# mLSTM decay-weight by value product moved to split float32r operands, with resized token-scratch slots

A Trainium2 kernel in Tile, reviewed for correctness before it was run.

## The reference

~~~python
import jax, jax.numpy as jnp
from jax import lax
import numpy as np
D_MODEL = 1024
BATCH = 1
SEQ = 512
DEPTH = 1
PLE_DIM = 256
ML_HEADS = 4
ML_DQK = 128
ML_DV = 256
ML_CONV = 4
ML_CHUNK = 64
SW_Q_HEADS = 16
SW_KV_HEADS = 4
SW_HEAD_DIM = 64
SW_WINDOW = 128
D_FF = 4 * D_MODEL
EPS = 1e-6
ML_QK_W = ML_HEADS * ML_DQK
ML_V_W = ML_HEADS * ML_DV
SW_Q_W = SW_Q_HEADS * SW_HEAD_DIM
SW_KV_W = SW_KV_HEADS * SW_HEAD_DIM
SPLIT_SIZES = (2 * ML_QK_W, ML_V_W, ML_V_W, 2 * ML_HEADS, SW_Q_W, SW_KV_W, SW_KV_W, D_MODEL, D_MODEL)
N_IN = sum(SPLIT_SIZES)
kernel_name = "hybrid_mlstm_swa_sink_parallel_block"
def rmsnorm(x, g):
    xf = x.astype(jnp.float32)
    xf = xf * lax.rsqrt(jnp.mean(xf * xf, axis=-1, keepdims=True) + EPS)
    return xf.astype(x.dtype) * g.astype(x.dtype)
def causal_depthwise_conv(x, w):
    c = x.shape[-1]
    return lax.conv_general_dilated(
        x, w.astype(x.dtype)[:, None, :], window_strides=(1,), padding=((ML_CONV - 1, 0),),
        dimension_numbers=("NWC", "WIO", "NWC"), feature_group_count=c)
def mlstm_chunkwise(q, k, v, ig, lf):
    B, S = q.shape[:2]
    L = ML_CHUNK
    nc = S // L
    def to_chunks(t):
        t = t.astype(jnp.float32).reshape((B, nc, L) + t.shape[2:])
        return jnp.moveaxis(jnp.moveaxis(t, 1, 0), 3, 2)
    xs = (to_chunks(q), to_chunks(k), to_chunks(v), to_chunks(ig), to_chunks(lf))
    causal = jnp.tril(jnp.ones((L, L), dtype=bool))
    def step(carry, chunk):
        C, n, m = carry
        qc, kc, vc, ic, fc = chunk
        b = jnp.cumsum(fc, axis=-1)
        log_d = jnp.where(causal, b[..., :, None] - b[..., None, :] + ic[..., None, :], -jnp.inf)
        inter = b + m[..., None]
        m_t = jnp.maximum(inter, jnp.max(log_d, axis=-1))
        scores = jnp.einsum("bhtk,bhsk->bhts", qc, kc) * jnp.exp(log_d - m_t[..., None])
        w_inter = jnp.exp(inter - m_t)
        num = (w_inter[..., None] * jnp.einsum("bhvk,bhtk->bhtv", C, qc)
               + jnp.einsum("bhts,bhsv->bhtv", scores, vc))
        den = w_inter * jnp.einsum("bhk,bhtk->bht", n, qc) + jnp.sum(scores, axis=-1)
        h = num / jnp.maximum(jnp.abs(den), jnp.exp(-m_t))[..., None]
        b_last = b[..., -1]
        log_w = b_last[..., None] - b + ic
        m_new = jnp.maximum(b_last + m, jnp.max(log_w, axis=-1))
        w = jnp.exp(log_w - m_new[..., None])
        decay = jnp.exp(b_last + m - m_new)
        C_new = decay[..., None, None] * C + jnp.einsum("bhs,bhsv,bhsk->bhvk", w, vc, kc)
        n_new = decay[..., None] * n + jnp.einsum("bhs,bhsk->bhk", w, kc)
        return (C_new, n_new, m_new), h
    H, dk, dv = q.shape[2], q.shape[3], v.shape[3]
    init = (jnp.zeros((B, H, dv, dk), jnp.float32), jnp.zeros((B, H, dk), jnp.float32),
            jnp.zeros((B, H), jnp.float32))
    _, h = lax.scan(step, init, xs)
    h = jnp.moveaxis(jnp.moveaxis(h, 2, 3), 0, 1)
    return h.reshape(B, S, H, dv)
def swa_with_sinks(q, k, v, sinks):
    B, S = q.shape[:2]
    W = SW_WINDOW
    nb = S // W
    G = SW_Q_HEADS // SW_KV_HEADS
    qb = q.reshape(B, nb, W, SW_KV_HEADS, G, SW_HEAD_DIM)
    def band(t):
        tb = t.reshape(B, nb, W, SW_KV_HEADS, SW_HEAD_DIM)
        prev = jnp.pad(tb, ((0, 0), (1, 0), (0, 0), (0, 0), (0, 0)))[:, :-1]
        return jnp.concatenate([prev, tb], axis=2)
    kb, vb = band(k), band(v)
    logits = jnp.einsum("bnqhgd,bnkhd->bnhgqk", qb, kb).astype(jnp.float32) * (SW_HEAD_DIM ** -0.5)
    qi = jnp.arange(W)[:, None]
    ki = jnp.arange(2 * W)[None, :]
    diff = qi + W - ki
    band_mask = (diff >= 0) & (diff < W)
    valid = band_mask[None] & ((jnp.arange(nb)[:, None, None] > 0) | (ki >= W)[None])
    logits = jnp.where(valid[None, :, None, None], logits, -jnp.inf)
    sink = sinks.astype(jnp.float32).reshape(SW_KV_HEADS, G)[None, None, :, :, None, None]
    m = jnp.maximum(jnp.max(logits, axis=-1, keepdims=True), sink)
    pexp = jnp.exp(logits - m)
    probs = pexp / (jnp.sum(pexp, axis=-1, keepdims=True) + jnp.exp(sink - m))
    out = jnp.einsum("bnhgqk,bnkhd->bnqhgd", probs.astype(v.dtype), vb)
    return out.reshape(B, S, SW_Q_W)
def setup_inputs(seed: int = 0) -> dict:
    key = jax.random.key(seed)
    ks = jax.random.split(key, 20)
    f32 = jnp.float32
    nrm = lambda k, shape, s: jax.random.normal(k, shape, f32) * s
    gain = lambda k, shape: 1.0 + 0.05 * jax.random.normal(k, shape, f32)
    b_if = jnp.concatenate([
        0.1 * jax.random.normal(ks[3], (DEPTH, ML_HEADS), f32),
        3.0 + 0.5 * jax.random.normal(ks[4], (DEPTH, ML_HEADS), f32),
    ], axis=-1)
    return {
        "x": jax.random.normal(ks[0], (BATCH, SEQ, D_MODEL), f32),
        "p": jax.random.normal(ks[1], (DEPTH, BATCH, SEQ, PLE_DIM), f32),
        "norm_mix_g": gain(ks[2], (DEPTH, D_MODEL)),
        "w_in": nrm(ks[5], (DEPTH, D_MODEL, N_IN), D_MODEL ** -0.5),
        "conv_qk": nrm(ks[6], (DEPTH, ML_CONV, 2 * ML_QK_W), ML_CONV ** -0.5),
        "b_if": b_if,
        "mlstm_norm_g": gain(ks[7], (DEPTH, ML_V_W)),
        "sinks": nrm(ks[8], (DEPTH, SW_Q_HEADS), 0.5),
        "w_branch_a": nrm(ks[9], (DEPTH, ML_V_W, D_MODEL), ML_V_W ** -0.5),
        "w_branch_b": nrm(ks[10], (DEPTH, SW_Q_W, D_MODEL), SW_Q_W ** -0.5),
        "w_out": nrm(ks[11], (DEPTH, D_MODEL, D_MODEL), D_MODEL ** -0.5),
        "norm_mlp_g": gain(ks[12], (DEPTH, D_MODEL)),
        "w_up": nrm(ks[13], (DEPTH, D_MODEL, D_FF), D_MODEL ** -0.5),
        "w_down": nrm(ks[14], (DEPTH, D_FF, D_MODEL), D_FF ** -0.5),
        "norm_ple_g": gain(ks[15], (DEPTH, D_MODEL)),
        "w_ple_gate": nrm(ks[16], (DEPTH, D_MODEL, D_MODEL), D_MODEL ** -0.5),
        "w_ple_proj": nrm(ks[17], (DEPTH, PLE_DIM, D_MODEL), PLE_DIM ** -0.5),
        "final_norm_g": gain(ks[18], (D_MODEL,)),
    }
def reference(x, p, norm_mix_g, w_in, conv_qk, b_if, mlstm_norm_g, sinks, w_branch_a, w_branch_b,
              w_out, norm_mlp_g, w_up, w_down, norm_ple_g, w_ple_gate, w_ple_proj, final_norm_g):
    B, S, _ = x.shape
    split_idx = [int(v) for v in np.cumsum(SPLIT_SIZES)[:-1]]
    for i in range(DEPTH):
        h = rmsnorm(x, norm_mix_g[i])
        proj = h @ w_in[i]
        qk_ml, v_ml, o_ml, if_pre, q_sw, k_sw, v_sw, g_a, g_b = jnp.split(proj, split_idx, axis=-1)
        qk_ml = jax.nn.silu(causal_depthwise_conv(qk_ml, conv_qk[i]))
        q_ml, k_ml = jnp.split(qk_ml, 2, axis=-1)
        q_ml = q_ml.reshape(B, S, ML_HEADS, ML_DQK) * (ML_DQK ** -0.5)
        k_ml = k_ml.reshape(B, S, ML_HEADS, ML_DQK)
        gates = (if_pre + b_if[i].astype(if_pre.dtype)).astype(jnp.float32)
        ig = gates[..., :ML_HEADS]
        lf = jax.nn.log_sigmoid(gates[..., ML_HEADS:])
        h_ml = mlstm_chunkwise(q_ml, k_ml, v_ml.reshape(B, S, ML_HEADS, ML_DV), ig, lf)
        h_ml = h_ml * lax.rsqrt(jnp.mean(h_ml * h_ml, axis=-1, keepdims=True) + EPS)
        h_ml = h_ml.reshape(B, S, ML_V_W).astype(x.dtype) * mlstm_norm_g[i].astype(x.dtype)
        y_a = jax.nn.sigmoid(o_ml) * h_ml
        y_b = swa_with_sinks(q_sw.reshape(B, S, SW_Q_HEADS, SW_HEAD_DIM),
                             k_sw.reshape(B, S, SW_KV_HEADS, SW_HEAD_DIM),
                             v_sw.reshape(B, S, SW_KV_HEADS, SW_HEAD_DIM), sinks[i])
        merged = jax.nn.sigmoid(g_a) * (y_a @ w_branch_a[i]) + jax.nn.sigmoid(g_b) * (y_b @ w_branch_b[i])
        x = x + merged @ w_out[i]
        u = rmsnorm(x, norm_mlp_g[i]) @ w_up[i]
        x = x + jnp.square(jax.nn.relu(u)) @ w_down[i]
        gate = jax.nn.sigmoid(rmsnorm(x, norm_ple_g[i]) @ w_ple_gate[i])
        x = x + gate * (p[i].astype(x.dtype) @ w_ple_proj[i])
    return rmsnorm(x, final_norm_g)
_drawn_inputs = setup_inputs
def setup_inputs(seed=0):
    import zlib
    import numpy as np
    out = dict(_drawn_inputs(seed))
    spreads = {}
    factors = {'mlstm_norm_g': 3.946, 'sinks': 24.968, 'norm_ple_g': 26.211}
    for name, (base, spread) in spreads.items():
        noise = np.random.default_rng([zlib.crc32(name.encode()), seed]).standard_normal(out[name].shape)
        drawn = base * np.exp(spread * noise) if base else spread * noise
        out[name] = __import__('jax').numpy.asarray(drawn.astype(out[name].dtype))
    for name, factor in factors.items():
        out[name] = (out[name] * factor).astype(out[name].dtype)
    return out
~~~

## The kernel before

This version passed the check below.

Parts that the change does not touch are left out, as marked.

~~~python
from contextlib import ExitStack
import numpy as np
import concourse.bass as bass
import concourse.tile as tile
from concourse import mybir
from concourse._compat import with_exitstack
from concourse.masks import make_identity
F32 = mybir.dt.float32
F32R = mybir.dt.float32r
AF = mybir.ActivationFunctionType
ALU = mybir.AluOpType
AX = mybir.AxisListType
P = 128
S = 512
D = 1024
NT = S // P
KT = D // P
EPS = 1e-6
NEG = -1e30
NH = 4
DV = 256
DFF = 4096
PLE = 256
NACT = 34
WB = 4
WRB = 4
LOOK = 2
LMB = 4
@with_exitstack
def block_kernel(
    ctx: ExitStack,
    tc: tile.TileContext,
    x: bass.AP,
    p: bass.AP,
    w_qkml: bass.AP,
    w_vml: bass.AP,
    w_o: bass.AP,
    w_vsif: bass.AP,
    w_qsw: bass.AP,
    w_ksw: bass.AP,
    w_ga: bass.AP,
    w_gb: bass.AP,
    w_a: bass.AP,
    w_b: bass.AP,
    w_out: bass.AP,
    w_up: bass.AP,
    w_down: bass.AP,
    w_pg: bass.AP,
    w_pp: bass.AP,
    g_mix: bass.AP,
    g_ml: bass.AP,
    g_mlp: bass.AP,
    g_ple: bass.AP,
    g_fin: bass.AP,
    conv: bass.AP,
    b_if: bass.AP,
    sinks: bass.AP,
    out: bass.AP,
):
    nc = tc.nc
    V, A, G, T = nc.vector, nc.scalar, nc.gpsimd, nc.tensor
    def pool(stack, name, **kw):
        return stack.enter_context(tc.tile_pool(name=name, bufs=1, reuse_waits="tile", **kw))
    PSUM = bass.MemoryType.PSUM
    st_s, st_a, st_p = ctx.enter_context(ExitStack()), ctx.enter_context(ExitStack()), ctx.enter_context(ExitStack())
    cp = pool(ctx, "cp")
    wp = pool(ctx, "wp")
    bp = pool(ctx, "bp")
    ap = pool(st_a, "ap")
    c1 = pool(st_s, "c1", side="right")
    sp = pool(st_s, "sp", side="right")
    pp = pool(st_p, "pp", space=PSUM)
    n_names = [0]
    def nm(s):
        n_names[0] += 1
        return f"{s}_{n_names[0]}"
    def ps_g():
        return pp.tile([P, 512], F32, tag="g", bufs=2, name=nm("psg"))
    def ps_t():
        return pp.tile([P, 512], F32, tag="t", bufs=2, name=nm("pst"))
    def ps_a():
        return pp.tile([P, 1024], F32, tag="a", bufs=2, name=nm("psa"))
    def four_a():
        a0, a1 = ps_a(), ps_a()
        return [a0[:, :512], a0[:, 512:], a1[:, :512], a1[:, 512:]]
    def act_f(n="f"):
        return ap.tile([P, 512], F32, tag="act", bufs=NACT, name=nm(n))
    def act_r(n="r"):
        return ap.tile([P, 512], F32R, tag="act", bufs=NACT, name=nm(n))
    def act_hl(n="s"):
        return [act_r(n), act_r(n)]
    def big_hl(n):
        hl = [bp.tile([P, KT, 512], F32R, tag="big", bufs=2, name=nm(n)) for _ in range(2)]
        return hl, [[t[:, k, :] for t in hl] for k in range(KT)]
    def tk(n):
        return sp.tile([P, NH * (DV + 1)], F32, tag="tk", bufs=4, name=nm(n))
    def tok_scratch(n="lm"):
        return sp.tile([P, D], F32, tag="lm", bufs=LMB, name=nm(n))
    def small(n, w, bufs=4):
        return cp.tile([P, w], F32, tag=f"{n}{w}", bufs=bufs, name=nm(n))
    def r32(t):
        return t.bitcast(F32)
    def split(dst, src, scale=None):
        if scale is None:
            done = A.copy(dst[0], src)
            V.tensor_sub(dst[1], src, r32(dst[0]))
            return done.ins
        else:
            A.activation(dst[0], src, AF.Copy, scale=scale)
            V.scalar_tensor_tensor(dst[1], src, scale, r32(dst[0]), ALU.mult, ALU.subtract)
    def load_raw(src, n):
        raw = wp.tile([P, 1024], F32, tag="wr", bufs=WRB, name=nm("wr"))
        nc.sync.dma_start(out=raw[:, :n], in_=src)
        return raw
    def load_w(src, n, dims, raw=None):
        if raw is None:
            raw = load_raw(src, n)
        parts = [wp.tile([P, 1024], F32R, tag=t, bufs=WB, name=nm(t))[:, :n] for t in ("wh", "wl")]
        split(parts, raw[:, :n])
        return [q.rearrange("p (k c) -> p k c", k=dims) for q in parts]
    def pairs(a, b):
        return [(a[0], b[0]), (a[0], b[1]), (a[1], b[0])]
    last_mm = [None]
    def chain(ps, ops, first, last, parts=False):
        for i, (l, r) in enumerate(ops):
            last_mm[0] = T.matmul(ps, l, r, start=first and i == 0, stop=last and i == len(ops) - 1, skip_group_check=parts)
    def quads(src, tags):
        t = []
        for i in range(len(tags)):
            if tags[i] == "wr":
                raw = wp.tile([P, 1024], F32, tag="wr", bufs=WRB, name=nm("wr"))[:, :1024]
            else:
                raw = sp.tile([P, 1024], F32, tag=tags[i], bufs=LMB if tags[i] == "lm" else 2, name=nm("wq"))
            nc.sync.dma_start(out=raw, in_=src[i])
            t.append(raw)
        return t
    def mm_T(ps, w, acts, first=True, last=True):
        ops = []
        for k in range(len(acts)):
            ops += pairs([q[:, k, :] for q in w], acts[k])
        chain(ps, ops, first, last)
    def mm_tok(ps, w, acts, m, first=True, last=True):
        ops = []
        for k in range(len(acts)):
            ops += pairs([q[:, m * P : (m + 1) * P] for q in acts[k]], [q[:, k, :] for q in w])
        chain(ps, ops, first, last)
    nc.scalar.preload_act_table_set("sqrt_and_others")
    ident = cp.tile([P, P], F32, name="ident")
    make_identity(nc, ident)
    ones = cp.tile([P, P], F32, name="ones")
    V.memset(ones, 1.0)
    eps_t = cp.tile([P, 1], F32, name="eps_t")
    V.memset(eps_t, EPS)
    zeros4 = c1.tile([4, P], F32, name="zeros4")
    V.memset(zeros4, 0.0)
    band = c1.tile([P, 2 * P], F32, name="band")
    G.memset(band, 0.0)
    G.affine_select(out=band, in_=band, pattern=[[1, 2 * P]], compare_op=ALU.is_gt, fill=NEG, base=0, channel_multiplier=-1)
    G.affine_select(out=band, in_=band, pattern=[[-1, 2 * P]], compare_op=ALU.is_ge, fill=NEG, base=P, channel_multiplier=1)
    tri = c1.tile([P, P], F32, name="tri")
    G.memset(tri, 0.0)
    G.affine_select(out=tri, in_=tri, pattern=[[1, P]], compare_op=ALU.is_ge, fill=NEG, base=0, channel_multiplier=-1)
    def cols(src, n, name, pool=cp):
        t = pool.tile([P, n], F32, name=name)
        nc.sync.dma_start(out=t, in_=src)
        return t
    xt = [tk("xt")[:, :D] for _ in range(NT)]
    def load_x(m, n=1):
        for c in range(n):
            o = slice(c * D // n, (c + 1) * D // n)
            nc.sync.dma_start(out=xt[m][:, o], in_=x[m * P : (m + 1) * P, o])
    grow = tok_scratch("grow")
    V.memset(grow, 0.0)
    nc.sync.dma_start(out=grow[:1, :], in_=g_mix)
    load_x(0, 2)
    vsif = [(0, 3), (3, 3), (6, 2)]
    wv = [load_raw(w_vsif[0, :, k0 * 264 : (k0 + n) * 264], n * 264) for k0, n in vsif]
    load_x(1)
    load_x(2)
    load_x(3)
    bif = c1.tile([P, 8], F32, name="bif")
    nc.sync.dma_start(out=bif, in_=b_if.broadcast_to([P, 8]))
    idle = ps_a()
    def stir(n):
        for i in range(n):
            tc.keep_in_program_order(T.matmul(idle[:, :P], ones, ones, start=True, stop=True))
    stir(9)
    gmix = ps_a()
    for c in range(2):
        T.matmul(gmix[:, c * 512 : (c + 1) * 512], ones, grow[:, c * 512 : (c + 1) * 512], start=True, stop=True)
    stir(4)
    def rstd_of(ss, n):
        w = ss.shape[1]
        sd = small("sd", w)
        A.activation(sd, ss, AF.Sqrt, bias=eps_t, scale=1.0 / n)
        rs = small("rs", w, 5)
        V.reciprocal(rs, sd)
        return rs
    xns = []
    def norm(m):
        xn = tok_scratch("xn")
        ss = small("ss", 1)
        A.activation(xn, xt[m], AF.Square, accum_out=ss)
        rs = rstd_of(ss, D)
        for c in range(2):
            o = slice(c * 512, (c + 1) * 512)
            V.scalar_tensor_tensor(xn[:, o], xt[m][:, o], rs, gmix[:, o], ALU.mult, ALU.mult)
        xns.append(xn)
    vs = []
    gt = c1.tile([P, NT, 8], F32, name="gt")
    h2, hT = big_hl("h")
    hf = []
    def turn(m):
        wide = ps_a() if m == NT - 1 else None
        for kq in range(2):
            ps = wide[:, kq * 512 : (kq + 1) * 512] if wide is not None else ps_t()
            for k in range(4):
                T.transpose(ps[:, k * P : (k + 1) * P], xns[m][:, kq * 512 + k * P : kq * 512 + (k + 1) * P], ident)
            done = split(
                [t[:, 4 * kq : 4 * kq + 4, m * P : (m + 1) * P] for t in h2],
                ps.rearrange("p (k c) -> p k c", k=4),
            )
        return done
    def values(m):
# ... lines 225 to 227 left out
        t = sp.tile([P, 256], F32, tag="vs", bufs=4, name=nm("vs"))
        A.copy(t, ps[:, :256])
        vs.append(t)
        return V.tensor_add(gt[:, m, :], ps[:, 256:264], bif)
    norm(0)
    turn(0)
    wv = [load_w(None, n * 264, n, raw) for (_, n), raw in zip(vsif, wv)]
    norm(1)
    values(0)
# ... lines 237 to 249 left out
    HALF = [slice(0, 64), slice(64, 128)]
    kk, kl = [], []
    for i in range(2):
        ps = proj_T(w_ksw, i, ps_t)
        both = [act_r("kk"), act_r("kk")]
        low = [act_r("kl"), act_r("kl")]
        for ab in range(2):
            s, o = HALF[ab], HALF[1 - ab]
# ... lines 258 to 260 left out
            nc.sync.dma_start(out=r32(low[ab])[o, :], in_=r32(low[ab])[s, :])
        kk.append(both)
        kl.append(low)
    gml = cols(g_ml, KT, "gml", c1)
    gmlp = cols(g_mlp, KT, "gmlp")
    gple = cols(g_ple, KT, "gple")
    cw = cols(conv, KT * 4, "cw", c1)
    sink = c1.tile([P, 16], F32, name="sink")
    nc.sync.dma_start(out=sink, in_=sinks.broadcast_to([P, 16]))
    dp = pool(ctx, "dp", space=bass.MemoryType.DRAM)
    god = [dp.tile([P, 2, 512], F32, name=nm("god")) for _ in range(4)]
# ... lines 272 to 303 left out
    rrd = dp.tile([4, 512], F32, name="rrd")
# ... lines 305 to 315 left out
    def h_part(tok, par):
        o = 0 if tok == 2 else 256
        return [[t[:, 2 * k + par - 1, o : o + 256] for t in h2] for k in range(4)]
    def hf_part(tok, par):
        return [hf[t + (2 if tok == 1 else 0)].rearrange("p (k two) c -> p k two c", two=2)[:, :, par - 1, :] for t in range(2)]
    with tc.issue_after(gate_in.ins):
        for m in range(NT):
            hf.append(tk("hf")[:, :D].rearrange("p (k c) -> p k c", k=KT))
            hi, lo = [r32(t[:, :, m * P : (m + 1) * P]) for t in h2]
            V.tensor_add(hf[m], hi, lo)
    A11, A12, A22 = h_part(1, 1), h_part(1, 2), h_part(2, 2)
    def h_sum(name, a, b, op):
        t = sp.tile([P, 4, 256], F32, tag="pT", bufs=2, name=nm(name))
# ... lines 329 to 332 left out
    def h_split(t):
        f = []
        for kh in range(2):
            hl = [q.rearrange("p (k c) -> p k c", k=2) for q in act_hl("hS")]
            split(hl, t[:, 2 * kh : 2 * kh + 2, :])
            f += [[q[:, k, :] for q in hl] for k in range(2)]
        return f
# ... lines 340 to 357 left out
    gc = c1.tile([P, NT * NT + NT, 4], F32, name="gc")
    for t in range(NT):
        V.tensor_copy(gc[:, t * NT : t * NT + t + 1, :], pgc[:, t * NT * 4 : (t * NT + t + 1) * 4].rearrange("p (a b) -> p a b", b=4))
    V.tensor_copy(gc[:, NT * NT :, :], pgc[:, NT * NT * 4 : (NT * NT + NT) * 4].rearrange("p (a b) -> p a b", b=4))
    for i in range(5, 8):
        o_proj(i)
    vm = []
    for m in range(NT):
        t = tk("vm").rearrange("p (h d) -> p h d", h=NH)
        G.memset(t[:, :, DV : DV + 1], 1.0)
        vm.append(t)
    def seven(form, prod, X, Y, Z, b, post):
        b11, b12, b21, b22 = b
        n = range(len(b11))
        for i in n:
            prod(X, A11, form(b11[i]), i, True)
        post("p1", X)
        for i in n:
            V.tensor_sub(b12[i], b22[i], b12[i])
            V.tensor_add(b11[i], b12[i], b11[i])
        for i in n:
            prod(X, A12, form(b21[i]), i, False, True)
        post("c11", X)
        for i in n:
            V.tensor_sub(b21[i], b21[i], b11[i])
            prod(Z, S2, form(b11[i]), i, True)
            V.tensor_sub(b11[i], b22[i], b11[i])
        post("t21", Z)
        for i in n:
            prod(Z, S1, form(b11[i]), i, False)
        post("t22", Z)
        for i in n:
            prod(Y, S3, form(b12[i]), i, True)
        post("c22", Y)
        for i in n:
            prod(Z, S4, form(b22[i]), i, False, True)
        post("c12", Z)
        for i in n:
            prod(Y, A22, form(b21[i]), i, False, True)
        post("c21", Y)
    def vml():
        raws = quads(w_vml, ["wr", "wr", "lm", "lm", "wr", "wr", "lm", "lm"])
        a, b = ps_a(), ps_a()
        X, Y, Z = [a[:, :512], a[:, 512:]], [b[:, :512], b[:, 512:]], [ps_g(), ps_g()]
        keep = {}
        def prod(ps, f, w, kh, first, last=False):
            for t in range(2):
                ops = []
                for k in range(2):
                    ops += pairs([h[:, t * P : (t + 1) * P] for h in f[2 * kh + k]], [h[:, k, :] for h in w])
                chain(ps[t], ops, first and kh == 0, last and kh == 1, True)
        def post(what, ps):
            for t in range(2):
                if what[0] == "c":
                    half, nh = int(what[1]), int(what[2]) - 1
                    o = vm[t + (2 if half == 1 else 0)][:, 2 * nh : 2 * nh + 2, :DV]
                    src = ps[t].rearrange("p (h d) -> p h d", h=2)
                if what == "p1":
                    keep["p1", t] = act_f("p1")
                    A.copy(keep["p1", t], ps[t])
                elif what == "c11":
                    A.copy(o, src)
                elif what[0] == "t":
                    keep[what, t] = act_f(what)
                    V.tensor_add(keep[what, t], ps[t], keep["p1", t])
                else:
                    k = keep["p1" if what == "c12" else "t" + what[1:], t]
                    V.tensor_add(o, src, k.rearrange("p (h d) -> p h d", h=2))
        seven(lambda r: load_w(None, 1024, 2, r), prod, X, Y, Z, [raws[2 * i : 2 * i + 2] for i in range(4)], post)
    vml()
    def gate_proj(wd):
        out_d = [None] * 4
        for j in range(2):
            raws = quads(wd[4 * j : 4 * j + 4], ["wr"] * 4 if j == 0 else ["pT"] * 2 + ["wr"] * 2)
            a, b = ps_a(), ps_a()
            two = lambda t: t.rearrange("p (n c) -> p n c", n=2)[:, :, :256]
            X, Y, Z = two(a), two(b), [ps_g()[:, :256], ps_g()[:, :256]]
            keep = {}
            res = [sp.tile([P, 2, 512], F32, tag="lm", bufs=LMB, name=nm("gr")) for _ in range(2)]
            def prod(ps, f, w, _, first, last=False):
                for t in range(2):
                    ops = []
                    for k in range(4):
                        ops += pairs([h[:, k, t * P : (t + 1) * P] for h in w], f[k])
                    chain(ps[:, t, :] if ps is not Z else ps[t], ops, first, last, True)
            def add(o, ps, k):
                if ps is Z:
                    for t in range(2):
                        V.tensor_add(o[:, t, :], ps[t], k[:, t, :])
                else:
                    V.tensor_add(o, ps, k)
            def post(what, ps):
                new = lambda: act_f(what).rearrange("p (n c) -> p n c", n=2)
                if what == "p1":
                    keep["p1"] = new()
                    A.copy(keep["p1"], ps)
                elif what[0] == "t":
                    keep[what] = new()
                    add(keep[what], ps, keep["p1"])
                else:
                    half, nh = int(what[1]), int(what[2]) - 1
                    o = res[nh][:, :, 256:] if half == 1 else res[nh][:, :, :256]
                    if what != "c11":
                        k = keep["p1" if what == "c12" else "t" + what[1:]]
                        add(k, ps, k)
                        ps = k
                    A.activation(o, ps, AF.Sigmoid)
            seven(lambda r: load_w(None, 1024, 4, r), prod, X, Y, Z, [raws[i : i + 1] for i in range(4)], post)
            for nh in range(2):
                d = dp.tile([P, 2, 512], F32, name=nm("gd"))
                nc.gpsimd.dma_start(out=d, in_=res[nh])
                out_d[2 * nh + j] = d
        return out_d
    loaded = {}
    def gate_of(put, i):
        if i % 2 == 0:
            loaded[0] = sp.tile([P, 2, 512], F32, tag="pT", bufs=2, name=nm("gl"))
            nc.sync.dma_start(out=loaded[0], in_=put[i // 2])
        return loaded[0][:, i % 2, :]
    gbd = gate_proj(w_gb)
    gad = gate_proj(w_ga)
    qs = {}
    def q_proj(i):
        ps = proj_T(w_qsw, i)
        for ab in range(2):
            s, o = HALF[ab], HALF[1 - ab]
            t = act_r("qs")
            A.copy(t[s, :], ps[s, :])
            V.tensor_sub(t[o, :], ps[s, :], r32(t[s, :]))
            qs[i, ab] = t
    for i in range(4):
        q_proj(i)
    qk = [None] * 8
    def qk_proj(i):
        ps = proj_T(w_qkml, i)
        acc = act_f("acc")
        A.activation(acc, ps, AF.Copy, scale=cw[:, i * 4 + 3 : i * 4 + 4])
        for s in range(1, 4):
            V.scalar_tensor_tensor(
                acc[:, s:], ps[:, : S - s], cw[:, i * 4 + 3 - s : i * 4 + 4 - s], acc[:, s:], ALU.mult, ALU.add
            )
        qk[i] = acc
    def silu(i):
        sg = act_f("sg")
        A.activation(sg, qk[i], AF.Sigmoid)
        V.scalar_tensor_tensor(qk[i], qk[i], P**-0.5 if i < 4 else 1.0, sg, ALU.mult, ALU.mult)
    yb = [None] * 8
    units = [(kp, n, ab) for kp in range(2) for n in range(NT) for ab in range(2)]
    probs = {}
    def swa_probs(kp, n, ab):
        k0 = max(n - 1, 0) * P
        ls = ps_a()
        for g in range(4):
            q = qs[kp * 4 + g, ab]
            o = ls[:, g * 256 : (g + 1) * 256]
            T.matmul(o, q[:, n * P : (n + 1) * P], kk[kp][ab][:, k0 : k0 + 256], start=True, stop=False)
            T.matmul(o, q[:, n * P : (n + 1) * P], kl[kp][ab][:, k0 : k0 + 256], start=False, stop=True)
        W = P if n == 0 else 2 * P
        kv = 2 * kp + ab
        sk = sink[:, kv * 4 : kv * 4 + 4]
        lm3 = tok_scratch().rearrange("p (g k) -> p g k", g=4)[:, :, :W]
        mx = small("mx", 4)
        for g in range(4):
            V.tensor_tensor_reduce(
                lm3[:, g, :], ls[:, g * 256 : g * 256 + W], band[:, 256 - W :], 0.125, sk[:, g : g + 1], ALU.add, ALU.max, mx[:, g : g + 1]
            )
        nmx = small("nmx", 4)
        V.tensor_scalar_mul(nmx, mx, -1.0)
        ds = small("ds", 4)
        V.tensor_sub(ds, sk, mx)
        es = small("es", 4)
        A.activation(es, ds, AF.Exp)
        sm = small("sm", 4)
        for g in range(4):
            A.activation(lm3[:, g, :], lm3[:, g, :], AF.Exp, bias=nmx[:, g : g + 1], accum_out=sm[:, g : g + 1])
        V.tensor_add(sm, sm, es)
        rc = small("rc", 4)
        V.reciprocal(rc, sm)
        V.tensor_tensor(lm3, lm3, rc.unsqueeze(2).broadcast_to([P, 4, W]), ALU.mult)
        probs[kp, n, ab] = lm3
    def swa_out(kp, n):
        nk = 1 if n == 0 else 2
        lm3 = [probs.pop((kp, n, ab)) for ab in range(2)]
        pTs = []
        for j in range(nk):
            pt = ps_a()
            for ab in range(2):
                for g in range(4):
                    c = ab * 512 + g * P
                    T.transpose(pt[:, c : c + P], lm3[ab][:, g, j * P : (j + 1) * P], ident)
            pT = sp.tile([P, 1024], F32, tag="pT", bufs=2, name=nm("pT"))
            A.copy(pT, pt)
            pTs.append(pT)
        o = ps_t()
        for j in range(nk):
            for ab in range(2):
                c = (2 * kp + ab) * 64
                T.matmul(
                    o[HALF[ab], :],
                    vs[n + 1 - nk + j][:, c : c + 64],
                    pTs[j][:, ab * 512 : (ab + 1) * 512],
                    start=j == 0,
                    stop=j == nk - 1,
                )
        for g in range(4):
            if n == 0:
                yb[kp * 4 + g] = act_hl("yb")
            split([t[:, n * P : (n + 1) * P] for t in yb[kp * 4 + g]], o[:, g * P : (g + 1) * P])
    fill = [lambda: qk_proj(0)] + [lambda i=i: q_proj(i) for i in range(4, 8)]
    fill += [lambda i=i: qk_proj(i) for i in (4, 1, 5, 2, 6, 3)]
    for u in range(LOOK):
        swa_probs(*units[u])
    for u in range(16):
        if u % 3 or u < 3:
            fill.pop(0)()
        if u + LOOK < 16:
            swa_probs(*units[u + LOOK])
        if u % 2:
            swa_out(*units[u][:2])
    qk_proj(7)
    for h in range(NH):
        silu(h)
        silu(4 + h)
    hs = [[act_f("hs") for _ in range(2)] for _ in range(NH)]
    hd = c1.tile([P, NH, NT], F32, name="hd")
    hss = c1.tile([P, NH, NT], F32, name="hss")
    wts = {}
    def h_of(h, t):
        return hs[h][t // 2][:, (t % 2) * DV : (t % 2 + 1) * DV]
    def ml_weights(h):
        pr = sp.tile([P, 512], F32, tag="pr", bufs=2, name=nm("pr"))
        nc.sync.dma_start(out=pr, in_=rrd[h : h + 1, :].broadcast_to([P, 512]))
        dg = act_f("dg")
        V.tensor_tensor(
            dg.rearrange("p (t j) -> p t j", t=NT),
            pr.rearrange("p (t j) -> p t j", t=NT),
            tri.unsqueeze(1).broadcast_to([P, NT, P]),
            ALU.add,
        )
        wT = []
        for s in range(NT):
            dm = act_f("dm")
            n0 = s * P
            for t in range(s, NT):
                src = dg if t == s else pr
                A.activation(
                    dm[:, t * P : (t + 1) * P],
                    src[:, t * P : (t + 1) * P],
                    AF.Exp,
                    bias=gc[:, t * NT + s, h : h + 1],
                )
            psc = ps_t()
            T.matmul(psc[:, n0:], qk[4 + h][:, n0 : n0 + P], qk[h][:, n0:], start=True, stop=True)
            V.tensor_mul(dm[:, n0:], psc[:, n0:], dm[:, n0:])
            wT.append(dm)
        wts[h] = wT
    def ml_out(h):
        wT = wts.pop(h)
        for t in range(NT):
            pn = ps_t()
            for s in range(t + 1):
                T.matmul(
                    pn[:, : DV + 1], wT[s][:, t * P : (t + 1) * P], vm[s][:, h, :], start=s == 0, stop=s == t
                )
            A.copy(h_of(h, t), pn[:, :DV])
            V.tensor_copy(hd[:, h, t : t + 1], pn[:, DV : DV + 1])
        den = small("den", NT, 2)
        V.scalar_tensor_tensor(den, hd[:, h, :], -1.0, hd[:, h, :], ALU.mult, ALU.max)
        V.tensor_max(den, den, gc[:, NT * NT :, h])
        rd = small("rd", NT, 3)
        V.reciprocal(rd, den)
        jk = act_f("jk")
        for t in range(NT):
            A.activation(jk[:, :DV], h_of(h, t), AF.Square, scale=rd[:, t : t + 1], accum_out=hss[:, h, t : t + 1])
        return rd
    def ml_norm(heads, rds):
        n = len(heads) * NT
        rs = rstd_of(hss[:, heads[0] : heads[-1] + 1, :].rearrange("p h t -> p (h t)"), DV)
        for j, h in enumerate(heads):
            V.tensor_mul(rs[:, j * NT : (j + 1) * NT], rs[:, j * NT : (j + 1) * NT], rds[j])
            for t in range(NT):
                V.tensor_scalar_mul(h_of(h, t), h_of(h, t), rs[:, j * NT + t : j * NT + t + 1])
    t2 = [None] * 8
    def branch_b(i):
        ps = ps_g()
        mm_T(ps, load_w(w_b[i], KT * P, KT), yb)
        t2[i] = act_f("gb")
        V.tensor_mul(t2[i], ps, gate_of(gbd, i))
    _, ya = big_hl("ya")
    def ya_of(h):
        for i in (2 * h, 2 * h + 1):
            sg = act_f("sy")
            pt = ps_t()
            for t in range(NT):
                T.transpose(pt[:, t * P : (t + 1) * P], h_of(h, t)[:, (i % 2) * P : (i % 2 + 1) * P], ident)
            V.scalar_tensor_tensor(sg, pt, gml[:, i : i + 1], gate_of(god, i), ALU.mult, ALU.mult)
            split(ya[i], sg)
    ml_weights(0)
    rds = []
    for h in range(NH):
        branch_b(2 * h)
        if h + 1 < NH:
            ml_weights(h + 1)
        rds.append(ml_out(h))
        branch_b(2 * h + 1)
        if h == 1:
            ml_norm([0, 1], rds)
        elif h > 1:
            ml_norm([h], rds[h:])
            ya_of(h - 2)
    ya_of(2)
    ya_of(3)
    mg = []
    for i in range(8):
        ps = ps_g()
        mm_T(ps, load_w(w_a[i], KT * P, KT), ya)
        sg = act_f("sga")
        V.tensor_mul(sg, ps, gate_of(gad, i))
        G.tensor_tensor(sg, sg, t2[i], ALU.add)
        m_ = act_hl("mg")
        split(m_, sg)
        mg.append(m_)
    st_s.close()
    st_p.close()
    xp = pool(ctx, "xp", side="right")
    pp = pool(ctx, "pq", space=PSUM)
    XK = xp.tile([P, NT, D], F32, name="xk")
    xk = [XK[:, m, :] for m in range(NT)]
    for m in range(NT):
        nc.sync.dma_start(out=xk[m], in_=x[m * P : (m + 1) * P, :])
    def pair():
        return pp.tile([P, 2, 512], F32, tag="pair", bufs=3, name=nm("psp"))
    def ps_g():
        return pp.tile([P, 512], F32, tag="g", bufs=2, name=nm("psg"))
    def columns_of(dst, k, g):
        ps = pair()[:, 0, :]
        for m in range(NT):
            T.transpose(ps[:, m * P : (m + 1) * P], xk[m][:, k * P : (k + 1) * P], ident)
        split(dst[k], ps, g[:, k : k + 1])
    x1b, x1 = big_hl("x1")
    for nh in range(2):
        if nh == 0:
            a, b = pair(), pair()
            pv = [a[:, 0, :], a[:, 1, :], b[:, 0, :], b[:, 1, :]]
        else:
            a = pair()
            pv = [a[:, 0, :], a[:, 1, :], ps_g(), ps_g()]
# ... lines 705 to 717 left out
    F = lambda: mp.tile([P, 8, 256], F32, tag="F", bufs=1, name=nm("F"))
    A21, A11, A22, A12, S1, S2, S3, S4 = range(8)
    rB = mp.tile([P, 512], F32, name="rB")
    p1 = np_.tile([P, 2, 512], F32, name="p1")
    psr = pair()[:, 0, :]
    for m in range(NT):
        junk = np_.tile([P, 7 * 256], F32, tag="uf", bufs=8, name=nm("junk"))[:, :D]
        ss = small("ss", 1)
        A.activation(junk, xk[m], AF.Square, accum_out=ss)
        dg = mp.tile([P, 512], F32, tag="rt", bufs=3, name=nm("dg"))[:, :P]
        V.tensor_scalar_mul(dg, ident, rstd_of(ss, D))
        T.matmul(psr[:, m * P : (m + 1) * P], ones, dg, start=True, stop=True)
    A.copy(rB, psr)
    def load_down(q):
        raws = []
        for c in range(8):
            if c < 6:
                t = np_.tile([P, 1024], F32, tag="wd", bufs=6, name=nm("wd"))
            else:
                t = wp.tile([P, 1024], F32, tag="wr", bufs=WRB, name=nm("wr"))[:, :1024]
            nc.sync.dma_start(out=t, in_=w_down[q * 8 + c])
            raws.append(t)
        return raws
    def up(q, uf):
        fs = None
        for f in range(8):
            ps = ps_g()
            mm_T(ps, load_w(w_up[q * 8 + f], KT * P, KT), x1)
            a = mp.tile([P, 512], F32, tag="rt", bufs=3, name=nm("rt"))
# ... lines 747 to 751 left out
            if f % 2:
                hl = [np_.tile([P, 7 * 256], F32R, tag="uf", bufs=8, name=nm("uf")) for _ in range(2)]
                cut = 3 * 256 if f == 7 else 0
                if cut:
                    split([t[:, :cut] for t in hl], fs[:, 1:4, :].rearrange("p a b -> p (a b)"))
                V.tensor_add(fs[:, S1, :], fs[:, A21, :], fs[:, A22, :])
                V.tensor_sub(fs[:, S3, :], fs[:, A11, :], fs[:, A21, :])
                V.tensor_sub(fs[:, S2, :], fs[:, S1, :], fs[:, A11, :])
                V.tensor_sub(fs[:, S4, :], fs[:, A12, :], fs[:, S2, :])
                split([t[:, cut:] for t in hl], fs[:, 1 + cut // 256 :, :].rearrange("p a b -> p (a b)"))
                uf.append(hl)
    def down(q, uf):
        raws = load_down(q)
        b11, b12, b21, b22 = [[raws[4 * kh + i] for kh in range(2)] for i in range(4)]
        X, Y, Z = pair(), pair(), pair()
        def form(raw):
            return load_w(None, 1024, 2, raw)
        def prod(ps, a, w, kh, first, last):
            for t in range(2):
                o = (a - 1) * 256 + t * P
                ops = []
                for k in range(2):
                    ops += pairs([h[:, o : o + P] for h in uf[2 * kh + k]], [h[:, k, :] for h in w])
                chain(ps[:, t, :], ops, first and kh == 0, last and kh == 1, True)
        def acc(ps, toks, n):
            o = XK[:, 2 * toks : 2 * toks + 2, n * 512 : (n + 1) * 512]
# ... lines 778 to 783 left out
        for kh in range(2):
            w = form(b11[kh])
            prod(X, A11, w, kh, True, False)
            V.tensor_add(b11[kh], b12[kh], b11[kh])
            w = form(b11[kh])
            prod(Y, S2, w, kh, True, False)
        if q == 0:
            A.copy(p1, X)
        else:
            V.tensor_add(p1, X, p1)
        acc(Y, 1, 1)
        for kh in range(2):
            w = form(b21[kh])
            prod(X, A12, w, kh, False, True)
            V.tensor_sub(b21[kh], b21[kh], b11[kh])
        acc(X, 1, 0)
# ... lines 800 to 803 left out
        for kh in range(2):
            V.tensor_sub(b11[kh], b22[kh], b11[kh])
            prod(Z, S1, form(b11[kh]), kh, True, False)
        acc(Z, 0, 1)
        acc_p1(1, 1)
        acc_p1(0, 0)
        for kh in range(2):
            prod(Y, A22, form(b21[kh]), kh, False, True)
        acc(Y, 0, 0)
        for kh in range(2):
            prod(Z, S4, form(b22[kh]), kh, False, True)
        acc(Z, 1, 1)
    def ple_rows():
        ep = pool(st_n, "ep")
        pT = [[ep.tile([P, 512], F32R, name=nm("pT")) for _ in range(2)] for _ in range(2)]
        for m in range(NT):
            t = ep.tile([P, PLE], F32, tag="ptok", bufs=4, name=nm("ptok"))
# ... lines 821 to 824 left out
            for k in range(2):
                split([q[:, m * P : (m + 1) * P] for q in pT[k]], ps[:, k * P : (k + 1) * P])
        return pT
    for q in range(4):
# ... lines 829 to 837 left out
    pe = [tp.tile([P, D], F32, name=nm("pe")) for _ in range(NT)]
    gfin = tp.tile([P, D], F32, name="gfin")
# ... lines 840 to 855 left out
    fs = cp.tile([P, NT, 4], F32, name="fs")
    with tc.issue_after(evicted):
        for m in range(NT):
            junk = tp.tile([P, D], F32, tag="junk", bufs=1, name=nm("junk"))
            ss = small("ss", 1)
            A.activation(junk, xk[m], AF.Square, accum_out=ss)
            rk.append(rstd_of(ss, D))
    def tmp(n):
        return tp.tile([P, 512], F32, tag="tmp", bufs=8, name=nm(n))
    def gate(m, c, n, ps):
# ... lines 866 to 872 left out
        if m < NT - 1:
            V.tensor_add(part, part, pr)
        else:
            V.scalar_tensor_tensor(part, part, -1.0, pr, ALU.mult, ALU.subtract)
        if c < D - 256:
            A.activation(sg[:, :n], part, AF.Square, accum_out=fs[:, m, c // 256 : c // 256 + 1])
        return part
    def one(n):
        return tp.tile([P, 1], F32, tag=n, bufs=4, name=nm(n))
    def inv_sqrt(ss):
        bits, y, t = one("bits"), one("iy"), one("it")
        I = mybir.dt.int32
# ... lines 885 to 890 left out
    def final(m, s, part):
        ss = one("fss")
        V.tensor_tensor_reduce(tmp("sq")[:, :256], part, part, 1.0, s, ALU.mult, ALU.add, ss)
        if m < NT - 1:
            rs = inv_sqrt(ss)
        else:
            sd, rs = one("fsd"), one("frs")
            A.activation(sd, ss, AF.Sqrt, scale=2.0**-26)
            V.reciprocal(rs, sd)
        o = xk[m][:, 512:]
        if m < NT - 1:
# ... lines 902 to 904 left out
            nc.sync.dma_start(out=out[m * P : (m + 1) * P, 512:], in_=o)
        else:
            V.scalar_tensor_tensor(o, o, rs, gfin[:, 512:], ALU.mult, ALU.mult)
            nc.sync.dma_start(out=out[m * P : (m + 1) * P, 512:], in_=o)
# ... lines 909 to 917 left out
    for m in range(NT):
        gate(m, 0, 512, pv[m])
        zs.append(tp.tile([P, 512], F32, name=nm("z")))
# ... lines 921 to 932 left out
_ORDER = [
# ... lines 934 to 983 left out
def kernel(**inputs):
# ... lines 985 to 990 left out
    for name in _ORDER:
        a = np.ascontiguousarray(laid[name])
        arrays[f"in_{name}"] = a
        args.append(nc.dram_tensor(f"in_{name}", a.shape, mybir.dt.from_np(a.dtype), kind="ExternalInput").ap())
    args.append(nc.dram_tensor("out_0", (S, D), F32, kind="ExternalOutput").ap())
# ... lines 996 to 1000 left out
~~~

## The change

The mLSTM output product, which ran as plain fp32 matmuls of `wT` against `vm`, now uses the hi/lo float32r scheme the rest of the kernel uses. Each head's decayed scores are split into packed hi/lo pieces, stored in five `act` tiles because later key blocks need fewer columns. The head's values, including the ones column, are split into two `lm` slots. Those slots are widened to `LMW` so four blocks of 257 columns fit, and `ml_out` then accumulates the three cross products per key block.

~~~diff
--- before.py
+++ after.py
@@ -25,8 +25,9 @@
 WB = 4
 WRB = 4
 LOOK = 2
 LMB = 4
+LMW = 1088
 @with_exitstack
 def block_kernel(
     ctx: ExitStack,
     tc: tile.TileContext,
@@ -94,9 +95,12 @@
         return hl, [[t[:, k, :] for t in hl] for k in range(KT)]
     def tk(n):
         return sp.tile([P, NH * (DV + 1)], F32, tag="tk", bufs=4, name=nm(n))
     def tok_scratch(n="lm"):
-        return sp.tile([P, D], F32, tag="lm", bufs=LMB, name=nm(n))
+        return sp.tile([P, LMW], F32, tag="lm", bufs=LMB, name=nm(n))[:, :D]
+    def head_values():
+        t = sp.tile([P, LMW], F32R, tag="lm", bufs=LMB, name=nm("vh"))[:, : NT * (DV + 1)]
+        return t.rearrange("p (s d) -> p s d", s=NT)
     def small(n, w, bufs=4):
         return cp.tile([P, w], F32, tag=f"{n}{w}", bufs=bufs, name=nm(n))
     def r32(t):
         return t.bitcast(F32)
@@ -129,9 +133,9 @@
         for i in range(len(tags)):
             if tags[i] == "wr":
                 raw = wp.tile([P, 1024], F32, tag="wr", bufs=WRB, name=nm("wr"))[:, :1024]
             else:
-                raw = sp.tile([P, 1024], F32, tag=tags[i], bufs=LMB if tags[i] == "lm" else 2, name=nm("wq"))
+                raw = tok_scratch("wq") if tags[i] == "lm" else sp.tile([P, 1024], F32, tag=tags[i], bufs=2, name=nm("wq"))
             nc.sync.dma_start(out=raw, in_=src[i])
             t.append(raw)
         return t
     def mm_T(ps, w, acts, first=True, last=True):
@@ -432,9 +436,9 @@
             a, b = ps_a(), ps_a()
             two = lambda t: t.rearrange("p (n c) -> p n c", n=2)[:, :, :256]
             X, Y, Z = two(a), two(b), [ps_g()[:, :256], ps_g()[:, :256]]
             keep = {}
-            res = [sp.tile([P, 2, 512], F32, tag="lm", bufs=LMB, name=nm("gr")) for _ in range(2)]
+            res = [tok_scratch("gr").rearrange("p (n c) -> p n c", n=2) for _ in range(2)]
             def prod(ps, f, w, _, first, last=False):
                 for t in range(2):
                     ops = []
                     for k in range(4):
@@ -593,10 +597,13 @@
             pr.rearrange("p (t j) -> p t j", t=NT),
             tri.unsqueeze(1).broadcast_to([P, NT, P]),
             ALU.add,
         )
-        wT = []
+        w0, w1, w2, l0, l1 = [act_r("wT") for _ in range(5)]
+        wT = [(w0, l0), (w1[:, : 3 * P], l1[:, : 3 * P]), (w2[:, : 2 * P], w2[:, 2 * P :]), (w1[:, 3 * P :], l1[:, 3 * P :])]
+        vhl = [head_values() for _ in range(2)]
         for s in range(NT):
+            split([v[:, s, :] for v in vhl], vm[s][:, h, :])
             dm = act_f("dm")
             n0 = s * P
             for t in range(s, NT):
                 src = dg if t == s else pr
@@ -608,18 +615,18 @@
                 )
             psc = ps_t()
             T.matmul(psc[:, n0:], qk[4 + h][:, n0 : n0 + P], qk[h][:, n0:], start=True, stop=True)
             V.tensor_mul(dm[:, n0:], psc[:, n0:], dm[:, n0:])
-            wT.append(dm)
-        wts[h] = wT
+            split(wT[s], dm[:, n0:])
+        wts[h] = wT, vhl
     def ml_out(h):
-        wT = wts.pop(h)
+        wT, vhl = wts.pop(h)
         for t in range(NT):
             pn = ps_t()
+            ops = []
             for s in range(t + 1):
-                T.matmul(
-                    pn[:, : DV + 1], wT[s][:, t * P : (t + 1) * P], vm[s][:, h, :], start=s == 0, stop=s == t
-                )
+                ops += pairs([w[:, (t - s) * P : (t - s + 1) * P] for w in wT[s]], [v[:, s, :] for v in vhl])
+            chain(pn[:, : DV + 1], ops, True, True)
             A.copy(h_of(h, t), pn[:, :DV])
             V.tensor_copy(hd[:, h, t : t + 1], pn[:, DV : DV + 1])
         den = small("den", NT, 2)
         V.scalar_tensor_tensor(den, hd[:, h, :], -1.0, hd[:, h, :], ALU.mult, ALU.max)
~~~

## The check

The check is the build for the chip, then a run in the instruction-level simulator with its race detector on. The run must end, and the outputs must be finite and agree with the reference within bounds. The ways it can end:

A. it passes
B. a data race: two accesses to the same memory (SBUF, PSUM or DRAM) that nothing orders, a PSUM bank conflict among them
C. a semaphore race: a wait that different increments can meet, or an increment or clear that is not ordered with a wait and can change what the wait sees
D. deadlock or hang: instructions wait on each other for ever, whether the build finds the cycle, the simulator stops, or the run times out
E. NaN or inf turns up in an output or on the way
F. wrong values: finite, but they differ from the reference by more than the check allows
G. a read of memory that was never written or still holds another tile's data, or an access out of bounds
H. the build refuses the kernel: no space, an operand or instruction that the hardware rules do not allow, or a check of the builder such as low-precision accumulation
I. the chip stops the program with an error

## The review, before the run

**Indices and layout.** `wT[s]` has width 512−128s, matching `dm[:, n0:]`: 512, 384, 256, 128. The pieces of `w1`, `l1` and `w2` do not overlap. `ml_out` reads `(t - s) * P`, which is correct because each piece now starts at column `n0`. `head_values` needs 4·257 = 1028 columns and has 1088. Safe.

**PSUM.** `pn[:, : DV + 1]` is 1028 bytes, within one 2 KiB bank (the Trainium skill, "PSUM — Partial Sum Buffer"). `chain(..., True, True)` starts on the first product and stops on the last. Safe.

**Ordering.** Tile derives every dependency here. The F32R tiles are written by `split`, which reads the hi one back through `r32`, and the products read them directly as float32r, as elsewhere.

**Numerics.** Dropping lo·lo is the kernel's existing practice. The ones column splits to 1 and 0. Safe.

**`lm` slots.** Two tiles per head, with heads h and h+1 live together, makes 4 = `LMB`. Head h+2 writes after `ml_out(h)` in program order. This fits exactly.

**SBUF.** The wider slots add 4·64·4 = 1 KiB per partition. The visible pools sum to roughly 202 KiB of about 208, so it probably fits, but some lines are hidden.

**float32r with 257 columns.** Every other visible float32r product has an even column count. An odd count is new and could be refused.

**`act` slots, the least trusted place.** `NACT = 34` is unchanged, but a head now holds five `wT` tiles instead of four. It also needs a transient `dm` while they are written. Slots are taken at first write, in code order.

First, the old code at `ml_weights(3)`:
- The base is `yb` 16, `t2[0..4]` 5, `hs[0]` and `hs[1]` 4, `wT(2)` 4, `qk` 2 and `dg` 1, which is 32.
- `dm0` and `dm1` bring it to 34.
- The last two score matmuls can then run ahead in the two `t` banks and free both `qk` tiles, so `dm2` and `dm3` fit. The old code used exactly 34.

Now the new code at `ml_weights(2)`, called after `branch_b(2)` and before `ml_out(1)`:
- `yb` is 16, needed until `branch_b(7)`.
- `wT(1)` is 5, needed by `ml_out(1)`.
- `t2[0..2]` is 3, needed by the merge.
- `hs[0]` is 2, needed by `ya_of(0)`.
- `qk[3]` and `qk[7]` are 2.
- `dg` is 1, still read at s = 3.
- That is 29, even with `qk[2]` and `qk[6]` already freed by running `psc` for s = 3 early.
- `w0`, `l0`, `w1`, `l1` make 33, and `dm2` makes 34.
- `split(wT[2], dm[:, n0:])` must then first-write `w2`, the 35th tile.

Nothing can free a slot at that point:
- `dm2` is released only by the split that wants `w2`.
- `dg` is released by the exp into `dm3`, which comes after `w2` in tag order.
- `wT(1)` needs all four `pn` products. `psc` for s = 3 holds one of the two `t` banks until `dm3` exists. A `pn` in the other bank waits for `hs[1][0]`, which is also later in `act` order.
- `yb` needs `branch_b(7)`. `branch_b(3)` must first evacuate `ps_g` into `t2[3]`, later again.
- `hs[0]` waits for `ml_norm([0, 1])` and `ya_of(0)`, both behind `ml_out(1)`.

The cycle is closed. Head 1 gets through, because the same sum there is 27 + 4 + 1 + 1 = 33. Head 3 would be worse: 33 with `dg`, 34 with `dm0`, and `w0` already blocked while `psc` for s = 1 cannot be evacuated. The slot deadlock should be reported when the schedule is built.

Chances: A 7%, B 1%, C 1%, D 68%, E 1%, F 2%, G 2%, H 17%, I 1%.

Forecast: D

## The result

The version deadlocked.

~~~text
DeadlockException: Deadlock detected!
Tile vh_700_3887 (needed by I-3889, InstTensorCopy from kernel.py::109) is waiting for a slot of tag 'lm' of pool 'sp' (bufs=4); all of that tag's slots are held by vh_628_3527, vh_629_3528, vh_663_3700, vh_664_3701.
Tile gl_726_4031 (needed by I-4032, InstDMACopy from kernel.py::479) is waiting for a slot of tag 'pT' of pool 'sp' (bufs=2); all of that tag's slots are held by gl_655_3688, gl_692_3875.
Tile wT_660_3697 (needed by I-3733, InstTensorCopy from kernel.py::109) is waiting for a slot of tag 'act' of pool 'ap' (bufs=34); all of that tag's slots are held by acc_569_3318, acc_579_3389, dg_657_3693, dm_669_3727, gb_619_3514, gb_649_3654, gb_654_3687, hs_588_3418, hs_589_3419, wT_623_3522, wT_624_3523, wT_625_3524, wT_626_3525, wT_627_3526, wT_658_3695, wT_659_3696, wT_661_3698, wT_662_3699, yb_382_2415, yb_383_2416, yb_384_2419, yb_385_2420, yb_386_2423, yb_387_2424, yb_388_2427, yb_389_2428, yb_500_2973, yb_501_2974, yb_502_2977, yb_503_2978, yb_504_2981, yb_505_2982, yb_506_2985, yb [cut]
Tile pst_674_3750 (needed by I-3751, InstMatmult from kernel.py::130) is waiting for a slot of tag 't' of pool 'pp' (bufs=2); all of that tag's slots are held by pst_672_3739, pst_673_3744.
Tile psg_717_3983 (needed by I-3990, InstMatmult from kernel.py::130) is waiting for a slot of tag 'g' of pool 'pp' (bufs=2); all of that tag's slots are held by psg_680_3796, psg_687_3843.
Tile wh_774_4277 (needed by I-4279, InstTensorCopy from kernel.py::109) is waiting for a slot of tag 'wh' of pool 'wp' (bufs=4); all of that tag's slots are held by wh_719_3986, wh_731_4048, wh_744_4135, wh_766_4237.
Tile wr_803_4431 (needed by I-4432, InstDMACopy from kernel.py::117) is waiting for a slot of tag 'wr' of pool 'wp' (bufs=4); all of that tag's slots are held by wr_773_4275, wr_780_4313, wr_788_4353, wr_795_4391.
If the tiles on a line above must be live at the same time, raise bufs= for their tag or give some of them another tag.
  line 1003, in kernel: with tile.TileContext(nc) as tc:
~~~

## The repair

A later version passed the same check. Against the failing version:

~~~diff
--- before.py
+++ after.py
@@ -15,19 +15,19 @@
 D = 1024
 NT = S // P
 KT = D // P
 EPS = 1e-6
 NEG = -1e30
 NH = 4
 DV = 256
 DFF = 4096
 PLE = 256
-NACT = 34
+NACT = 36
 WB = 4
 WRB = 4
 LOOK = 2
 LMB = 4
 LMW = 1088
 @with_exitstack
 def block_kernel(
     ctx: ExitStack,
     tc: tile.TileContext,
@@ -88,23 +88,23 @@
         return ap.tile([P, 512], F32, tag="act", bufs=NACT, name=nm(n))
     def act_r(n="r"):
         return ap.tile([P, 512], F32R, tag="act", bufs=NACT, name=nm(n))
     def act_hl(n="s"):
         return [act_r(n), act_r(n)]
     def big_hl(n):
         hl = [bp.tile([P, KT, 512], F32R, tag="big", bufs=2, name=nm(n)) for _ in range(2)]
         return hl, [[t[:, k, :] for t in hl] for k in range(KT)]
     def tk(n):
-        return sp.tile([P, NH * (DV + 1)], F32, tag="tk", bufs=4, name=nm(n))
+        return sp.tile([P, NH * (DV + 2)], F32, tag="tk", bufs=4, name=nm(n))
     def tok_scratch(n="lm"):
         return sp.tile([P, LMW], F32, tag="lm", bufs=LMB, name=nm(n))[:, :D]
     def head_values():
-        t = sp.tile([P, LMW], F32R, tag="lm", bufs=LMB, name=nm("vh"))[:, : NT * (DV + 1)]
+        t = sp.tile([P, LMW], F32R, tag="lm", bufs=LMB, name=nm("vh"))[:, : NT * (DV + 2)]
         return t.rearrange("p (s d) -> p s d", s=NT)
     def small(n, w, bufs=4):
         return cp.tile([P, w], F32, tag=f"{n}{w}", bufs=bufs, name=nm(n))
     def r32(t):
         return t.bitcast(F32)
     def split(dst, src, scale=None):
         if scale is None:
             done = A.copy(dst[0], src)
             V.tensor_sub(dst[1], src, r32(dst[0]))
@@ -362,19 +362,19 @@
     gc = c1.tile([P, NT * NT + NT, 4], F32, name="gc")
     for t in range(NT):
         V.tensor_copy(gc[:, t * NT : t * NT + t + 1, :], pgc[:, t * NT * 4 : (t * NT + t + 1) * 4].rearrange("p (a b) -> p a b", b=4))
     V.tensor_copy(gc[:, NT * NT :, :], pgc[:, NT * NT * 4 : (NT * NT + NT) * 4].rearrange("p (a b) -> p a b", b=4))
     for i in range(5, 8):
         o_proj(i)
     vm = []
     for m in range(NT):
         t = tk("vm").rearrange("p (h d) -> p h d", h=NH)
-        G.memset(t[:, :, DV : DV + 1], 1.0)
+        G.memset(t[:, :, DV:], 1.0)
         vm.append(t)
     def seven(form, prod, X, Y, Z, b, post):
         b11, b12, b21, b22 = b
         n = range(len(b11))
         for i in n:
             prod(X, A11, form(b11[i]), i, True)
         post("p1", X)
         for i in n:
             V.tensor_sub(b12[i], b22[i], b12[i])
@@ -592,20 +592,26 @@
         pr = sp.tile([P, 512], F32, tag="pr", bufs=2, name=nm("pr"))
         nc.sync.dma_start(out=pr, in_=rrd[h : h + 1, :].broadcast_to([P, 512]))
         dg = act_f("dg")
         V.tensor_tensor(
             dg.rearrange("p (t j) -> p t j", t=NT),
             pr.rearrange("p (t j) -> p t j", t=NT),
             tri.unsqueeze(1).broadcast_to([P, NT, P]),
             ALU.add,
         )
-        w0, w1, w2, l0, l1 = [act_r("wT") for _ in range(5)]
-        wT = [(w0, l0), (w1[:, : 3 * P], l1[:, : 3 * P]), (w2[:, : 2 * P], w2[:, 2 * P :]), (w1[:, 3 * P :], l1[:, 3 * P :])]
+        if h < 2:
+            room = bp.tile([P, KT, 512], F32R, tag="big", bufs=2, name=nm("wT"))
+            w0, w1, l0, l1 = [room[:, k, :] for k in range(4)]
+            w2 = [room[:, 4, : 2 * P], room[:, 4, 2 * P :]]
+        else:
+            w0, w1, l0, l1 = [act_r("wT") for _ in range(4)]
+            w2 = [sp.tile([P, 2 * P], F32R, tag="vs", bufs=4, name=nm("wT")) for _ in range(2)]
+        wT = [(w0, l0), (w1[:, : 3 * P], l1[:, : 3 * P]), w2, (w1[:, 3 * P :], l1[:, 3 * P :])]
         vhl = [head_values() for _ in range(2)]
         for s in range(NT):
             split([v[:, s, :] for v in vhl], vm[s][:, h, :])
             dm = act_f("dm")
             n0 = s * P
             for t in range(s, NT):
                 src = dg if t == s else pr
                 A.activation(
                     dm[:, t * P : (t + 1) * P],
@@ -619,19 +625,19 @@
             split(wT[s], dm[:, n0:])
         wts[h] = wT, vhl
     def ml_out(h):
         wT, vhl = wts.pop(h)
         for t in range(NT):
             pn = ps_t()
             ops = []
             for s in range(t + 1):
                 ops += pairs([w[:, (t - s) * P : (t - s + 1) * P] for w in wT[s]], [v[:, s, :] for v in vhl])
-            chain(pn[:, : DV + 1], ops, True, True)
+            chain(pn[:, : DV + 2], ops, True, True)
             A.copy(h_of(h, t), pn[:, :DV])
             V.tensor_copy(hd[:, h, t : t + 1], pn[:, DV : DV + 1])
         den = small("den", NT, 2)
         V.scalar_tensor_tensor(den, hd[:, h, :], -1.0, hd[:, h, :], ALU.mult, ALU.max)
         V.tensor_max(den, den, gc[:, NT * NT :, h])
         rd = small("rd", NT, 3)
         V.reciprocal(rd, den)
         jk = act_f("jk")
         for t in range(NT):
@@ -644,20 +650,22 @@
             V.tensor_mul(rs[:, j * NT : (j + 1) * NT], rs[:, j * NT : (j + 1) * NT], rds[j])
             for t in range(NT):
                 V.tensor_scalar_mul(h_of(h, t), h_of(h, t), rs[:, j * NT + t : j * NT + t + 1])
     t2 = [None] * 8
     def branch_b(i):
         ps = ps_g()
         mm_T(ps, load_w(w_b[i], KT * P, KT), yb)
         t2[i] = act_f("gb")
         V.tensor_mul(t2[i], ps, gate_of(gbd, i))
-    _, ya = big_hl("ya")
+    ya = []
     def ya_of(h):
+        if not ya:
+            ya.extend(big_hl("ya")[1])
         for i in (2 * h, 2 * h + 1):
             sg = act_f("sy")
             pt = ps_t()
             for t in range(NT):
                 T.transpose(pt[:, t * P : (t + 1) * P], h_of(h, t)[:, (i % 2) * P : (i % 2 + 1) * P], ident)
             V.scalar_tensor_tensor(sg, pt, gml[:, i : i + 1], gate_of(god, i), ALU.mult, ALU.mult)
             split(ya[i], sg)
     ml_weights(0)
     rds = []
~~~

## Which parts matter

Each of these was run through the same check:

- only the part of the repair at lines 24 to 24 (from `NACT = 34`) of the failing version: deadlocked ("DeadlockException: Deadlock detected! / Tile gl_734_4077 (needed by I-4078, InstDMACopy from kernel.py::479) is waiting for a slot of tag 'pT' of pool 'sp' (bufs=2); all of that tag's slots are held by gl_692_3875, gl_726_4031. / Tile psg_742_4132 (needed by I-4139, InstMatmult from kernel.py::130) is waiting for a slot of tag 'g' of pool 'pp' (bufs=2); all of that tag's slots are held by psg_717_3983, psg_729_4045.")
- only the part of the repair at lines 97 to 97 (from `return sp.tile([P, NH * (DV + 1)], F32, tag="tk", bufs=4, name=nm(n))`) of the failing version: was refused by the build ("AssertionError: tensor_copy free size mismatch: AP[0] has 257 elements per partition, AP[1] has 258 elements per partition /   line 1004, in kernel: block_kernel(tc, *args) /   line 662, in block_kernel: ml_weights(0)")
- only the part of the repair at lines 101 to 101 (from `t = sp.tile([P, LMW], F32R, tag="lm", bufs=LMB, name=nm("vh"))[:, : NT`) of the failing version: was refused by the build ("AssertionError: tensor_copy free size mismatch: AP[0] has 258 elements per partition, AP[1] has 257 elements per partition /   line 1004, in kernel: block_kernel(tc, *args) /   line 662, in block_kernel: ml_weights(0)")
- only the part of the repair at lines 601 to 602 (from `w0, w1, w2, l0, l1 = [act_r("wT") for _ in range(5)]`) of the failing version: deadlocked ("DeadlockException: Deadlock detected! / Tile gl_728_4071 (needed by I-4072, InstDMACopy from kernel.py::479) is waiting for a slot of tag 'pT' of pool 'sp' (bufs=2); all of that tag's slots are held by gl_685_3868, gl_720_4025. / Tile pst_703_3920 (needed by I-3921, InstMatmult from kernel.py::623) is waiting for a slot of tag 't' of pool 'pp' (bufs=2); all of that tag's slots are held by pst_699_3901, pst_701_3911.")
- only the part of the repair at lines 628 to 655 (from `chain(pn[:, : DV + 1], ops, True, True)`) of the failing version: was refused by the build ("AssertionError: matmul output free dimension mismatch: expected 257 (rhs free dimension), but got 258 /   line 1006, in kernel: block_kernel(tc, *args) /   line 670, in block_kernel: rds.append(ml_out(h))")
- the repair without its part at lines 24 to 24 (from `NACT = 34`) of the failing version: deadlocked ("DeadlockException: Deadlock detected! / Tile gl_728_4071 (needed by I-4072, InstDMACopy from kernel.py::479) is waiting for a slot of tag 'pT' of pool 'sp' (bufs=2); all of that tag's slots are held by gl_683_3866, gl_720_4025. / Tile pst_701_3918 (needed by I-3919, InstMatmult from kernel.py::623) is waiting for a slot of tag 't' of pool 'pp' (bufs=2); all of that tag's slots are held by pst_697_3899, pst_699_3909.")

## Why

**The fault.** The change replaces four fp32 `dm` tiles per head, kept as `wT`, by five split tiles: `w0, w1, w2, l0, l1 = [act_r("wT") for _ in range(5)]`. A temporary `dm` is also live while each is filled. All of them use tag `act`, whose `NACT = 34` was left as it was. The loop calls `ml_weights(h + 1)` before `ml_out(h)`, so two heads' weights are live together.

**The waiter.** Tile names count upwards. `gb_654` and `gl_655` come from `branch_b(2)`. Next, `ml_weights(2)` names its `pr`, then `dg_657`, then `wT_658` to `wT_662`, which are `w0, w1, w2, l0, l1`. The waiter `wT_660` is therefore `w2`, first written by the `A.copy` in `split(wT[s], dm[:, n0:])` at s = 2. `dm_669` is that trip's `dm`.

**The count.** The line is cut, but before `yb` it names 18 holders:
- 2 `acc`
- `dg_657` and `dm_669`
- 3 `gb`
- 2 `hs`
- head 1's `wT_623` to `wT_627`
- `w0`, `w1`, `l0`, `l1` of head 2

The 16 `yb` tiles (8 pairs) make 34. `w2` is the 35th.

**The cycle.** Every holder was first written before the waiter in code order, and each is released only after it.
- `dm_669` is released by the `V.tensor_sub` of the split that needs `w2`.
- `dg_657` is released by the s = 3 exp, which writes a later `act` tile.
- Head 1's `wT` is released by `ml_out(1)`, which follows `ml_weights(2)`. Its second `pn`, `pst_674`, has no `t` slot. `pst_672`, the s = 3 score, waits for a later `dm`. `pst_673`, the first `pn`, is copied into `hs[1][0]`, also a later `act` tile.
- `yb` is read until `branch_b(7)`. `psg_680`, of `branch_b(3)`, cannot be evacuated until `t2[3]` gets an `act` slot.
- `hs[0]` is read by `ya_of(0)`, and the `gb` tiles by the final merge.
- The two `acc` tiles are read by head 3's scores.

The lines for `lm` (`vh_700`, head 3), `pT`, `g`, `wh` and `wr` concern work queued behind this.

**The repair.** Two parts act on the deadlock, and neither suffices alone.
- The part at lines 601 to 602 moves the weights of heads 0 and 1 into a `big` tile. For heads 2 and 3 it keeps four `act` tiles and puts `w2` into `vs`. Alone, it deadlocked with `pst_703` waiting. By name count that is head 3's s = 3 score, behind its s = 1 and s = 2 scores. The full repair without the `NACT` part stops at the same place, as `pst_701`. No `act` line is printed for these two runs; the count from the code is `yb` 16, `t2[0..4]` 5, `hs` 4, head 2's `wT` 4, `qk` 2 and `dg` 1, which is 32. `dm` and `w0` fill 34, and `l0` has none.
- `NACT = 36` alone also deadlocked. The excerpt shows `gl_734`, of `branch_b(6)`, and `psg_742`, of `branch_b(7)`, waiting, so the block moved on to head 3. No `act` line is printed for that run. By count, head 3's `w2` is then the 37th tile.

Together they add real room for tiles that must be live at once. The full repair, which includes both, passed, so it cures the fault and does not merely silence the check.

The widening to `DV + 2` does not touch the `act` count. Three of its pieces, run alone, were refused for shape mismatches; the `G.memset` piece was not run alone.

**Not settled.** Whether 35 slots would do; whether `NACT = 36` and lines 601 to 602 suffice without the rest; whether moving `big_hl("ya")` into `ya_of` was needed (all not run). Whether 257 float32r columns would be accepted is also open, because the runs that kept that width throughout deadlocked.

## On a chip

Nothing reaches a chip, because the cycle over slots is found while the schedule is built and no program comes out. The cycle is real for 34 slots and this order; if such waits were emitted, the engines would wait for ever, since the Trainium skill's "Debugging Trainium Hangs" lists an unsatisfiable set of waits as a cause of hangs.

## The review in hindsight

The forecast was right, and the message confirms its tile count item by item. The deciding step counted live `act` tiles at `ml_weights(2)` to 29, added "`w0`, `l0`, `w1`, `l1`" and `dm2` to reach 34, and found that the split "must then first-write `w2`, the 35th tile". The waiter is that tile, `wT_660`.

The review then closed each way out. The message shows two of these directly: `pst_672` and `pst_673` hold both `t` slots, and `psg_680` and `psg_687` hold both `g` slots. The review also gave the count by which head 1 gets through, 33; all five of head 1's `wT` tiles are among the holders.

Its remark that head 3 "would be worse" fits the `NACT = 36` run, which got further and deadlocked again. The old kernel's use of "exactly 34" is a count that no run above tests. The estimate of "roughly 202 KiB" is given without its sum.

Under H the review named the odd width of 257 and the SBUF estimate, without saying how the 17% divides. The repair makes that width even, but no run tests whether it mattered.

## What to carry to other kernels

When a change turns one tile per step into a hi/lo pair, recount the tag's live tiles at every trip, with the temporary source tile and the previous trip's set if the loop prefetches. The worst trip may be a late one: here head 1 passed, head 2 stuck, and two more slots only moved the block on to head 3. For each holder, find its last reader; if that reader comes after the waiter and needs a later tile of the same tag, or a PSUM slot when all of those are held by results waiting for such a tile, that holder cannot make room for the waiter. When this is so for every holder, the schedule deadlocks.
